# A change to a kernel

A Trainium2 kernel in Tile for eight cores. Each change is traced through the code before it is run; then its result is given, and at the end why.

## The inputs

From the reference program:

~~~python
D_MODEL = 1024
BATCH = 1
SEQ = 512
DEPTH = 1
D_MIX = D_MODEL
HEAD_DIM = 64
D_POOL = D_MIX // 4
D_CONV = D_MIX // 4
D_NSA = D_MIX // 2
N_POOL_GROUPS = 4
POOL_GROUP = D_POOL // N_POOL_GROUPS
POOL_WINDOWS = (2, 4, 8, 16)
CONV_WIDTH = 3
N_HEADS = D_NSA // HEAD_DIM
N_KV = 2
GROUP = N_HEADS // N_KV
D_KV = N_KV * HEAD_DIM
CMP_BLOCK = 32
CMP_STRIDE = 16
CMP_HIDDEN = 128
SLC_BLOCK = 64
N_SELECT = 16
N_LOCAL = 2
WINDOW = 512
Q_BLOCK = 128
N_BUCKETS = 32
MAX_DISTANCE = 128
ALPHA = (2 * DEPTH) ** 0.25
BETA = (8 * DEPTH) ** -0.25
LN_EPS = 1e-5
NEG = -1e30
FORCED = 1e9
PROJ_SIZES = (D_POOL, D_POOL,
              D_CONV, D_CONV, D_CONV, D_CONV,
              D_NSA, D_KV, D_KV, D_KV, D_KV, D_KV, D_KV, 3 * N_HEADS, D_NSA)
D_PROJ = sum(PROJ_SIZES)
kernel_name = 'hymba_pool_conv_nsa_deepnorm'
_drawn_inputs = setup_float32
def setup_float32(seed: int = 0) -> dict:
    key = jax.random.key(0)
    ks = jax.random.split(key, 16)
    f = jnp.float32
    nrm = lambda k, s: jax.random.normal(k, s, f)
    return {
        'x': nrm(ks[0], (BATCH, SEQ, D_MODEL)),
        'w_in': nrm(ks[1], (DEPTH, D_MODEL, D_PROJ)) * D_MODEL ** -0.5,
        'w_out': nrm(ks[2], (DEPTH, D_MIX, D_MODEL)) * (D_MIX ** -0.5 * BETA),
        'pool_w': nrm(ks[3], (DEPTH, N_POOL_GROUPS, POOL_GROUP, POOL_GROUP)) * POOL_GROUP ** -0.5,
        'pool_scale': 1.0 + 0.1 * nrm(ks[4], (DEPTH, D_POOL)),
        'conv_w': nrm(ks[5], (DEPTH, CONV_WIDTH, D_CONV)) * CONV_WIDTH ** -0.5,
        'cmp_pe_k': 0.1 * nrm(ks[6], (DEPTH, CMP_BLOCK, HEAD_DIM)),
        'cmp_w1_k': nrm(ks[7], (DEPTH, CMP_BLOCK * HEAD_DIM, CMP_HIDDEN)) * (CMP_BLOCK * HEAD_DIM) ** -0.5,
        'cmp_w2_k': nrm(ks[8], (DEPTH, CMP_HIDDEN, HEAD_DIM)) * (2.0 * CMP_HIDDEN ** -0.5),
        'cmp_pe_v': 0.1 * nrm(ks[9], (DEPTH, CMP_BLOCK, HEAD_DIM)),
        'cmp_w1_v': nrm(ks[10], (DEPTH, CMP_BLOCK * HEAD_DIM, CMP_HIDDEN)) * (CMP_BLOCK * HEAD_DIM) ** -0.5,
        'cmp_w2_v': nrm(ks[11], (DEPTH, CMP_HIDDEN, HEAD_DIM)) * (2.0 * CMP_HIDDEN ** -0.5),
        'rel_bias': 0.5 * nrm(ks[12], (N_BUCKETS, N_HEADS)),
        'ln_g': 1.0 + 0.02 * nrm(ks[13], (DEPTH, D_MODEL)),
        'ln_b': 0.02 * nrm(ks[14], (DEPTH, D_MODEL)),
    }
def setup_float32(seed=0):
    import zlib
    import numpy as np
    out = dict(_drawn_inputs(seed))
    spreads = {}
    factors = {'pool_scale': 4.648,
     'cmp_pe_k': 25.372,
     'cmp_pe_v': 5.549,
     'rel_bias': 3.026,
     'ln_g': 7.517,
     'ln_b': 7.879}
    for name, (base, spread) in spreads.items():
        noise = np.random.default_rng([zlib.crc32(name.encode()), seed]).standard_normal(out[name].shape)
        drawn = base * np.exp(spread * noise) if base else spread * noise
        out[name] = __import__('jax').numpy.asarray(drawn.astype(out[name].dtype))
    for name, factor in factors.items():
        out[name] = (out[name] * factor).astype(out[name].dtype)
    return out
def setup_inputs():
    return {k: jnp.asarray(v).astype(jnp.bfloat16) for k, v in setup_float32(0).items()}
~~~

## The kernel

This version passes the check below.

~~~python
import math
import ml_dtypes
import numpy as np
import concourse.bass as bass
from concourse import mybir
from concourse.libnrt import (
    PhysicalAddress,
    get_dma_mask_from_physical,
    logical_to_physical_core_id,
)
BF = mybir.dt.bfloat16
F32 = mybir.dt.float32
ACT = mybir.ActivationFunctionType
ALU = mybir.AluOpType
ALPHA = 2.0 ** 0.25
NEG = -1e30
VLEN = 640 + 992
def input_shard_spec():
    all8 = ("core_a", "core_b", "hbm")
    return {
        "pool_w": (None, ("core_a", "core_b"), None, "hbm"),
        "pool_scale": (None, all8),
        "conv_w": (None, None, all8),
        "rel_bias": (None, all8),
        "cmp_w1_k": (None, ("core_b", "hbm"), None),
        "cmp_w1_v": (None, ("core_b", "hbm"), None),
        "cmp_pe_k": (None, ("core_b", "hbm"), None),
        "cmp_pe_v": (None, ("core_b", "hbm"), None),
    }
def _bucket(n):
    n = max(n, 0)
    if n < 16:
        return n
    v = np.float32(np.log(np.float32(n) / np.float32(16.0)))
    large = 16 + int(np.float32(v / np.float32(math.log(8.0))) * np.float32(16))
    return min(large, 31)
def _onehot():
    oh = np.zeros((33, VLEN), np.float32)
    for i in range(640):
        d = 511 - i
        oh[_bucket(d) if d >= 0 else 32, i] = 1.0
    for i in range(992):
        d = i - 511
        oh[_bucket(d) if d >= 0 else 32, 640 + i] = 1.0
    return oh.astype(ml_dtypes.bfloat16)
class Route:
    def __init__(self, arm, rank):
        logical = arm.logical - arm.logical % 8 + rank
        phys = logical_to_physical_core_id(logical, arm.node_id_4, trn_type="TRN2")
        pa = PhysicalAddress.from_phys(phys)
        self.pnc, self.rid = pa.pnc, pa.rid
        self.mask = get_dma_mask_from_physical(arm.pa.phys, phys)
def _engines(mask, taken, n):
    free = [e for e in range(16) if (mask & ~taken) >> e & 1][:n]
    assert len(free) == n
    return sum(1 << e for e in free)
def _sends(arm, items, n):
    taken, out = 0, []
    for rank, src, dst, sem in items:
        r = Route(arm, rank)
        m = _engines(r.mask, taken, n)
        taken |= m
        out.append(bass.RemoteDMATransfer(
            dma_engine_mask=m, srcs=[src],
            dsts=[bass.Dst(dst, rid=r.rid, pnc=r.pnc, write_sem=sem.sem)],
            alu_op=bass.HOSTGEN_ALU_COPY))
    return out
def kernel(tc, ins, outs):
    nc = tc.nc
    x, w_in, w_out, out = ins["x"][0], ins["w_in"][0], ins["w_out"][0], outs[0][0]
    POOL = [mybir.EngineType.Pool]
    onehot_d = nc.inline_tensor(_onehot(), name="onehot_const")
    p = np.arange(128)
    pair_d = nc.inline_tensor((0.25 * (p[:, None] % 32 == p[None, :] % 32)).astype(np.float32), name="pair_const")
    hi = np.float32(ml_dtypes.bfloat16(ALPHA))
    al = np.zeros((64, 32), np.float32)
    al[np.arange(32), np.arange(32)] = hi
    al[np.arange(32) + 32, np.arange(32)] = np.float32(ALPHA) - hi
    alpha_d = nc.inline_tensor(al.astype(ml_dtypes.bfloat16), name="alpha_const")
    band = np.zeros((8, 128, 3, 128), np.float32)
    for c in range(8):
        w = (2, 4, 8, 16)[c // 2]
        d = p[None, :] - p[:, None]
        inside = (d >= 0) & (d < w)
        eye = (d == 0).astype(np.float32)
        band[c, :, 0] = inside / np.minimum(p + 1, w)[None, :] - eye
        band[c, :, 1] = inside / w - eye
        d = d + 128
        band[c, :, 2] = ((d >= 0) & (d < w)) / w
    band_d = nc.inline_tensor((0.5 * band).astype(ml_dtypes.bfloat16), name="band_const")
    vec_d = nc.dram_tensor("bias_vec", [VLEN], BF)
    w_r = w_in.rearrange("(k p) c -> p k c", p=128)
    with (
        tc.sbuf_pool(name="sb", bufs=1) as sb,
        tc.sbuf_pool(name="wk", bufs=8) as wk,
        tc.psum_pool(name="ps", bufs=1) as ps,
        tc.manual_schedule(),
    ):
        def bank(name, shape=(128, 512), dt=F32, tag="bank", bufs=4):
            return ps.tile(list(shape), dt, name=name, tag=tag, bufs=bufs)
        onehot = sb.tile([33, VLEN], BF, name="onehot")
        relb = sb.tile([33, 1], BF, name="relb")
        pe = sb.tile([8, 128], BF, name="pe")
        xs = [sb.tile([128, 1024], BF, name=f"xs{n}") for n in range(4)]
        w1 = sb.tile([128, 8, 128], BF, name="w1")
        w2 = sb.tile([128, 8, 99], BF, name="w2")
        w3 = sb.tile([128, 8, 128], BF, name="w3")
        w4 = sb.tile([128, 8, 128], BF, name="w4")
        def wload(dst, lo, n, off):
            nc.sync.dma_start(out=dst[:, :, lo:lo + n], in_=w_r[:, :, bass.ds(off, n)])
        def xload(eng, n):
            eng.dma_start(out=xs[n][:], in_=x[n * 128:(n + 1) * 128, :])
        nc.vector.memset(relb[:], NEG)
        xload(nc.scalar, 0)
        nc.scalar.dma_start(out=relb[0:32, :], in_=ins["rel_bias"][:, :])
        nc.scalar.dma_start(out=onehot[:], in_=onehot_d[:, :])
        xload(nc.scalar, 1)
        pid_s = nc.sync.partition_id()
        j = pid_s % 4
        g = pid_s // 4
        nz = (j + 3) // 4
        offa = j * 128 + nz * 128 + g * 64 + 2048
        offb = j * 128 + nz * 256 + g * 64 + 2176
        wload(w1, 0, 64, offa)
        wload(w1, 64, 64, offb)
        xload(nc.sync, 2)
        xload(nc.sync, 3)
        ident = sb.tile([128, 128], BF, name="ident")
        flip = sb.tile([128, 128], BF, name="flip")
        valid = sb.tile([128, 4], F32, name="valid")
        zero = sb.tile([128, 512], BF, name="zero")
        warm = sb.tile([128, 1], F32, name="warm")
        fin = sb.tile([128, 2, 8, 256], BF, name="fin")
        nc.vector.memset(warm[:], 0.0)
        nc.vector.memset(ident[:], 1.0)
        nc.vector.memset(flip[:], 1.0)
        nc.vector.memset(valid[:], 1.0)
        nc.vector.memset(zero[:].bitcast(F32), 0.0)
        nc.gpsimd.dma_start(out=pe[:, 0:64], in_=ins["cmp_pe_k"][0])
        nc.gpsimd.dma_start(out=pe[:, 64:128], in_=ins["cmp_pe_v"][0])
        nc.gpsimd.affine_select(out=ident[:], in_=ident[:], pattern=[[1, 128]], compare_op=ALU.is_equal, fill=0.0, base=0, channel_multiplier=-1)
        nc.gpsimd.affine_select(out=flip[:], in_=flip[:], pattern=[[1, 128]], compare_op=ALU.is_equal, fill=0.0, base=-127, channel_multiplier=1)
        nc.gpsimd.affine_select(out=valid[:], in_=valid[:], pattern=[[128, 4]], compare_op=ALU.is_ge, fill=0.0, base=-31, channel_multiplier=1)
        nc.scalar.activation(warm[:], warm[:], ACT.Exp)
        V = sb.tile([128, 4, 2, 65], BF, name="V")
        nc.gpsimd.memset(V[:, :, :, 64:65], 1.0)
        vc = sb.tile([31, 65], BF, name="vc")
        nc.gpsimd.memset(vc[:, 64:65], 1.0)
        half = sb.tile([128, 1], F32, name="half")
        nc.gpsimd.memset(half[:], -0.5)
        eps = sb.tile([128, 2], F32, name="eps")
        nc.gpsimd.memset(eps[:, 0:1], 0.0)
        nc.gpsimd.memset(eps[:, 1:2], 1e-5)
        u = sb.tile([128, 514], BF, name="u")
        nc.gpsimd.memset(u[64:96, 0:2], 0.0)
        junk = bank("junk", tag="o", bufs=2)
        def idle(n, t=junk):
            for _ in range(n):
                nc.tensor.matmul(t[:], lhsT=zero[:, 0:128], rhs=zero[:], start=True, stop=True)
        kvl = sb.tile([128, 512], BF, name="kvl")
        xT = sb.tile([128, 2, 8, 256], BF, name="xT")
        def xturn(n):
            h, c = n // 2, n % 2 * 128
            pa = bank(f"pxa{n}", (128, 5, 128), BF, tag="pt", bufs=2)
            pb = bank(f"pxb{n}", (128, 3, 128), BF)
            for k in range(8):
                to = pa[:, k, :] if k < 5 else pb[:, k - 5, :]
                nc.tensor.transpose(to, xs[n][:, k * 128:(k + 1) * 128], ident[:])
            nc.vector.tensor_copy(xT[:, h, 0:5, c:c + 128], pa[:])
            nc.scalar.copy(xT[:, h, 5:8, c:c + 128], pb[:])
        def proj(w, m, name, h=None, ks=range(8), p=None, **where):
            if p is None:
                p = bank(name, (128, 512) if h is None else (128, 256), **where)
            for k in ks:
                rhs = xT[:, :, k, :] if h is None else xT[:, h, k, :]
                nc.tensor.matmul(p[0:m, :], lhsT=w[:, k, :], rhs=rhs, start=(k == 0), stop=(k == 7))
            return p
        kT = [sb.tile([128, 256], BF, name=f"kT{h}") for h in range(2)]
        vT = [sb.tile([128, 256], BF, name=f"vT{h}") for h in range(2)]
        kvmine = sb.tile([128, 512], BF, name="kvmine")
        hall = sb.tile([128, 4, 62], F32, name="hall")
        yall = sb.tile([128, 2, 8, 32], BF, name="yall")
        idle(5)
        xturn(0)
        seg = VLEN // 4
        pv = bank("pvec")
        for a in range(4):
            nc.tensor.matmul(pv[a * 32:a * 32 + 32, 0:seg], lhsT=relb[:].to_broadcast([33, 32]), rhs=onehot[:, a * seg:(a + 1) * seg], start=True, stop=True)
        vec = sb.tile([128, seg], BF, name="vec")
        nc.scalar.copy(vec[:], pv[:, 0:seg])
        nc.sync.dma_start(out=vec_d[:].rearrange("(a n) -> a n", a=4), in_=vec[0:128:32, :])
        ppe = bank("ppe", (128, 8), BF)
        nc.tensor.transpose(ppe[:], pe[:], ident[0:8, 0:8])
        nc.vector.tensor_copy(kvl[:, 496:504], ppe[:])
        xturn(1)
        every = [kT[0][:], kT[1][:], vT[0][:], vT[1][:], kvl[:], hall[:], yall[:], fin[:]]
        with tc.collective(replica_groups=[list(range(8))], shared_outs=every, sems=9) as cc:
            sc, ska, skb, sv, sh, sya, syb, sfa, sfb = cc.sems
            def send_kv(h):
                for arm in tc.SwitchCoreId(POOL, n=256):
                    me = arm.logical % 8
                    g0, jj = me - me % 4, me % 4
                    if jj == 3:
                        cc.wait_entry_barrier(synchronizes=every[:5])
                        continue
                    items = []
                    for r in range(4):
                        if jj == 0:
                            lo, hi = (256 * h - 8 * r * h, 256 - 8 * r + 232 * h + 8 * r * h)
                            items.append((g0 + r, kvmine[:, lo + 8 * r:hi + 8 * r], kvl[:, lo:hi], sc))
                        elif jj == 1:
                            items.append((g0 + r, kvmine[:, h * 256:h * 256 + 256], kT[h][:], (ska, skb)[h]))
                        else:
                            items.append((g0 + r, kvmine[:, h * 256:h * 256 + 256], vT[h][:], sv))
                    cc.remote_dma_fused(_sends(arm, items, 4))
            p1 = proj(w1, 128, "p1a", 0)
            nc.scalar.copy(kvmine[:, 0:256], p1[:])
            send_kv(0)
            xturn(2)
            xturn(3)
            p1 = proj(w1, 128, "p1b", 1)
            nc.vector.tensor_copy(kvmine[:, 256:512], p1[:])
            send_kv(1)
            cc.wait_inc(ska, 4, acquire=[kT[0][:]])
            cc.wait_inc(skb, 4, acquire=[kT[1][:]])
            cc.wait_inc(sv, 8, acquire=[vT[0][:], vT[1][:]])
            cc.wait_inc(sc, 8, acquire=[kvl[:]])
            wload(w2, 0, 64, pid_s * 64 + 1536)
            wload(w2, 64, 32, pid_s * 32 + 1024)
            wload(w2, 96, 3, pid_s * 3 + 2816)
            tbr = sb.tile([128, 512], BF, name="tbr")
            tbc = sb.tile([31, 512], BF, name="tbc")
            nc.sync.dma_start(out=tbr[:], in_=bass.AP(vec_d, 0, [[1, 128], [1, 512]]))
            nc.sync.dma_start(out=tbc[:], in_=bass.AP(vec_d, 640, [[16, 31], [1, 512]]))
            wc = sb.tile([128, 8, 128], BF, name="wc")
            nc.sync.dma_start(out=wc[0:64], in_=ins["cmp_w1_k"][0].rearrange("(l d) h -> d l h", d=64))
            nc.sync.dma_start(out=wc[64:128], in_=ins["cmp_w1_v"][0].rearrange("(l d) h -> d l h", d=64))
            gate_a = sb.tile([1, 2], BF, name="gate_a")
            nc.sync.dma_start(out=gate_a[:], in_=kvmine[0:1, 256:258])
            wload(w4, 0, 64, (pid_s // 2) * 64)
            wload(w4, 64, 32, pid_s * 32 + 768)
            wload(w4, 96, 32, pid_s * 32 + 512)
            convw = sb.tile([128, 3], BF, name="convw")
            with nc.allow_non_contiguous_dma(reason="96 values"):
                nc.gpsimd.dma_start(out=convw[64:96, :], in_=ins["conv_w"][0].rearrange("k c -> c k"))
            w2c = sb.tile([128, 128], BF, name="w2c")
            nc.gpsimd.dma_start(out=w2c[:, 0:64], in_=ins["cmp_w2_k"][0])
            nc.gpsimd.dma_start(out=w2c[:, 64:128], in_=ins["cmp_w2_v"][0])
            poolw = sb.tile([64, 32], BF, name="poolw")
            nc.gpsimd.dma_start(out=poolw[:], in_=ins["pool_w"][0, 0])
            pscb = sb.tile([64, 32], BF, name="pscb")
            nc.gpsimd.dma_start(out=pscb[:], in_=ins["pool_scale"][:, :].to_broadcast([64, 32]))
            cwf = sb.tile([128, 3], F32, name="cwf")
            nc.gpsimd.tensor_scalar(cwf[64:96, :], convw[64:96, :], 4.0, None, ALU.mult)
            q2 = sb.tile([99, 512], BF, name="q2")
            qd = sb.tile([128, 512], BF, name="qd")
            tb = sb.tile([128, 512], BF, name="tb")
            p20 = proj(w2, 99, "p20", 0)
            ptb = bank("ptb")
            nc.tensor.matmul(ptb[:], lhsT=flip[:], rhs=tbr[:], start=True, stop=True)
            p21 = proj(w2, 99, "p21", 1, ks=range(4), tag="o", bufs=2)
            nc.scalar.mul(q2[:, 0:256], p20[0:99, :], 0.125)
            nc.vector.tensor_copy(qd[64:128, 0:256], q2[0:64, 0:256])
            nc.vector.tensor_copy(tb[:, 256:512], ptb[:, 256:512])
            gate = sb.tile([128, 4, 3], F32, name="gate")
            S, PT, pTs, os_ = {}, {}, {}, {}
            def qk(i):
                w = (i + 1) * 128
                for b in range(2):
                    r = slice(b * 64, b * 64 + 64)
                    S[i, b] = bank(f"s{i}{b}")
                for lo in range(0, w, 256):
                    n = min(256, w - lo)
                    for b in range(2):
                        r = slice(b * 64, b * 64 + 64)
                        nc.tensor.matmul(S[i, b][:, lo:lo + n], lhsT=(q2, qd)[b][r, i * 128:w], rhs=kT[lo // 256][r, 0:n], start=True, stop=True)
            def softmax_one(i, b):
                w = (i + 1) * 128
                e = wk.tile([128, 512], F32, name="e")
                nm = wk.tile([128, 1], F32, name="nm")
                nc.vector.tensor_tensor_reduce(e[:, 0:w], S[i, b][:, 0:w], tb[:, 384 - i * 128:512], -1.0, 3e38, ALU.add, ALU.min, nm[:])
                PT[i, b] = wk.tile([128, 512], BF, name="pr")
                nc.scalar.activation(PT[i, b][:, 0:w], e[:, 0:w], ACT.Exp, bias=nm[:], scale=-1.0)
            def softmax(i):
                for b in range(2):
                    softmax_one(i, b)
            def transposes(i, tag="pt", bufs=2):
                pts = []
                for b in range(2):
                    pts.append(bank(f"pt{i}{b}", (128, 512), BF, tag=tag, bufs=bufs))
                    for k in range(i + 1):
                        ks = slice(k * 128, (k + 1) * 128)
                        nc.tensor.transpose(pts[b][:, ks], PT[i, b][:, ks], ident[:])
                    pTs[i, b] = wk.tile([128, 512], BF, name=f"pT{b}")
                return pts
            def pcopy(i, pts, b, dve=None):
                w = (i + 1) * 128
                if b == 0 if dve is None else dve:
                    nc.vector.tensor_copy(pTs[i, b][:, 0:w], pts[b][:, 0:w])
                else:
                    nc.scalar.copy(pTs[i, b][:, 0:w], pts[b][:, 0:w])
            def oview(ch):
                return os_[ch][:, 0:390].rearrange("p (i b d) -> p i b d", i=2, b=3)
            def values(i):
                o = oview(i // 2)
                for b in range(2):
                    for k in range(i + 1):
                        nc.tensor.matmul(o[:, i % 2, b + 1, :], lhsT=pTs[i, b][:, k * 128:(k + 1) * 128], rhs=V[:, k, b, :], start=(k == 0), stop=(k == i))
            def values_c(i):
                ch = i // 2
                if ch not in os_:
                    os_[ch] = bank(f"o{ch}", tag="o", bufs=2)
                nc.tensor.matmul(oview(ch)[:, i % 2, 0, :], lhsT=p1T[:, i * 128:(i + 1) * 128], rhs=vc[:], start=True, stop=True)
            def inverse(ch):
                wgt = wk.tile([128, 2, 3], F32, name="wgt")
                nc.vector.reciprocal(wgt[:], oview(ch)[:, :, :, 64])
                return wgt
            def gated(ch, wgt):
                nc.vector.tensor_tensor(wgt[:], wgt[:], gate[:, 2 * ch:2 * ch + 2, :], ALU.mult)
            def weigh(ch, wgt):
                o = oview(ch)
                on = wk.tile([128, 2, 3, 64], BF, name="on")
                nc.vector.tensor_tensor(on[:], o[:, :, :, 0:64], wgt[:].unsqueeze(3).to_broadcast([128, 2, 3, 64]), ALU.mult)
                return on
            def turn(ch, on):
                oT = bank(f"oT{ch}", (64, 256), tag="pt", bufs=2)
                for i in range(2):
                    for b in range(3):
                        nc.tensor.matmul(oT[:, i * 128:(i + 1) * 128], lhsT=on[:, i, b, :], rhs=ident[:], start=(b == 0), stop=(b == 2))
                return oT
            yT = sb.tile([128, 512], BF, name="yT")
            qk(0)
            proj(w2, 99, "p21", 1, ks=range(4, 8), p=p21)
            softmax(0)
            nc.scalar.mul(q2[:, 256:512], p21[0:99, :], 0.125)
            qk(1)
            nc.vector.tensor_copy(tb[:, 0:256], ptb[:, 0:256])
            softmax(1)
            nc.vector.tensor_copy(qd[64:128, 256:512], q2[0:64, 256:512])
            hk = bank("hk", (128, 64))
            hv = bank("hv", (128, 64))
            for l in range(8):
                for h, b in ((hk, 0), (hv, 64)):
                    nc.tensor.matmul(h[:, 0:32], lhsT=wc[b:b + 64, l, :], rhs=kvl[b:b + 64, l:l + 497:16], start=(l == 0), stop=(l == 7))
            part = sb.tile([128, 2, 31], F32, name="part")
            for b, h in enumerate((hk, hv)):
                nc.vector.tensor_scalar(part[:, b, :], h[:, 0:31], h[:, 31:32], None, ALU.add)
            pts = transposes(0)
            pcopy(0, pts, 0, False)
            pcopy(0, pts, 1, False)
            qk(2)
            qk(3)
            for arm in tc.SwitchCoreId(POOL, n=256):
                me = arm.logical % 8
                g0, jj = me - me % 4, me % 4
                src = part[:].rearrange("p b n -> p (b n)")
                cc.remote_dma_fused(_sends(arm, [(g0 + r, src, hall[:, jj, :], sh) for r in range(4)], 4))
            cc.wait_inc(sh, 16, acquire=[hall[:]])
            nc.gpsimd.tensor_tensor(poolw[:], poolw[:], pscb[:], ALU.mult)
            wload(w3, 0, 64, pid_s * 64 + 2840)
            gate_b = sb.tile([1, 2], F32, name="gate_b")
            nc.sync.dma_start(out=gate_b[:], in_=part[0:1, 0, 0:2])
            wload(w3, 64, 32, pid_s * 32 + 256)
            wload(w3, 96, 32, pid_s * 32 + 1280)
            bandt = sb.tile([128, 3, 128], BF, name="bandt")
            nc.sync.dma_start(out=bandt[:], in_=band_d[bass.ds(pid_s, 1)].rearrange("a p k t -> p (a k) t"))
            xr = sb.tile([64, 2, 1024], BF, name="xr")
            x_h = x.rearrange("(h t) c -> t h c", h=2)
            for d in range(2):
                nc.sync.dma_start(out=xr[d * 32:d * 32 + 32], in_=x_h[bass.ds(pid_s * 32, 32)])
            wo = sb.tile([128, 8, 1024], BF, name="wo")
            for q in range(4):
                rs = slice(q * 2, q * 2 + 2)
                nc.sync.dma_start(out=wo[0:64, rs], in_=w_out[512 + q * 128:640 + q * 128].rearrange("(r p) c -> p r c", p=64))
                nc.sync.dma_start(out=wo[64:96, rs], in_=w_out[q * 64:q * 64 + 64].rearrange("(r p) c -> p r c", p=32))
                nc.sync.dma_start(out=wo[96:128, rs], in_=w_out[256 + q * 64:320 + q * 64].rearrange("(r p) c -> p r c", p=32))
            gb = sb.tile([128, 2, 256], BF, name="gb")
            for v, name in enumerate(("ln_g", "ln_b")):
                for q in range(4):
                    nc.sync.dma_start(out=gb[q * 32:q * 32 + 32, v, :], in_=ins[name][:, q * 256:(q + 1) * 256].to_broadcast([32, 256]))
            pairt = sb.tile([128, 128], F32, name="pairt")
            nc.gpsimd.dma_start(out=pairt[:], in_=pair_d[:, :])
            alpha = sb.tile([64, 32], BF, name="alpha")
            nc.gpsimd.dma_start(out=alpha[:], in_=alpha_d[:, :])
            softmax(2)
            pvtg = bank("pvt", (128, 1024), BF, tag="o", bufs=2)
            pvt = pvtg[:, 0:512].rearrange("p (k c) -> p k c", k=4)
            pg = pvtg[:, 512:544].bitcast(F32).rearrange("p (i c) -> p i c", i=4)[:, :, 0:3]
            for i in range(4):
                nc.tensor.matmul(pg[:, i, :], lhsT=q2[96:99, i * 128:(i + 1) * 128], rhs=ident[96:99, 96:99], start=True, stop=True)
            for k in range(4):
                nc.tensor.transpose(pvt[:, k, :], vT[k // 2][:, k % 2 * 128:k % 2 * 128 + 128], ident[:])
            pt1 = transposes(1)
            softmax_one(3, 0)
            p4 = proj(w4, 128, "p4", tag="o", bufs=2)
            hz = sb.tile([128, 62], F32, name="hz")
            nc.vector.tensor_reduce(hz[:], hall[:].rearrange("p j f -> p f j"), mybir.AxisListType.X, ALU.add)
            ht = sb.tile([128, 62], F32, name="ht")
            nc.scalar.activation(ht[:], hz[:], ACT.Tanh, scale=0.5)
            nc.scalar.activation(gate[:], pg, ACT.Tanh, scale=4.0)
            nc.gpsimd.tensor_scalar(gate[:], gate[:], 1.0, None, ALU.add)
            nc.gpsimd.tensor_tensor(gate[:, :, 0], gate[:, :, 0], valid[:], ALU.mult)
            softmax_one(3, 1)
            pcopy(1, pt1, 1)
            hs = sb.tile([128, 62], BF, name="hs")
            nc.vector.scalar_tensor_tensor(hs[:], ht[:], 1.0, hz[:], ALU.add, ALU.mult)
            nc.vector.tensor_copy(V[:, :, :, 0:64], pvt.rearrange("p k (b d) -> p k b d", b=2))
            pcopy(1, pt1, 0)
            pkv = bank("pkv", (128, 256))
            nc.tensor.matmul(pkv[0:64, 0:31], lhsT=w2c[:, 0:64], rhs=hs[:, 0:31], start=True, stop=True)
            nc.tensor.matmul(pkv[0:31, 64:128], lhsT=hs[:, 31:62], rhs=w2c[:, 64:128], start=True, stop=True)
            pv4 = sb.tile([128, 512], BF, name="pv4")
            nc.scalar.copy(pv4[:], p4[:])
            kcT = sb.tile([64, 31], BF, name="kcT")
            nc.vector.tensor_scalar(kcT[:], pkv[0:64, 0:31], 0.5, None, ALU.mult)
            nc.vector.tensor_scalar(vc[:, 0:64], pkv[0:31, 64:128], 0.5, None, ALU.mult)
            s1 = bank("s1", (128, 4, 32))
            for i in range(4):
                nc.tensor.matmul(s1[:, i, 0:31], lhsT=tbc[:, i * 128:(i + 1) * 128], rhs=flip[0:31, 97:128], start=(i == 0), stop=False)
            for i in range(4):
                nc.tensor.matmul(s1[:, i, 0:31], lhsT=q2[0:64, i * 128:(i + 1) * 128], rhs=kcT[:], start=False, stop=(i == 3))
            pt2 = transposes(2)
            for i in range(4):
                nc.tensor.matmul(pkv[:, 128 + i * 32:160 + i * 32], lhsT=pv4[0:64, i * 128:(i + 1) * 128], rhs=poolw[:], start=True, stop=True)
            m1 = sb.tile([128, 4], F32, name="m1")
            nc.vector.tensor_reduce(m1[:], s1[:, :, 0:31], mybir.AxisListType.X, ALU.max)
            e1 = sb.tile([128, 4, 31], F32, name="e1")
            nc.vector.tensor_tensor(e1[:], s1[:, :, 0:31], m1[:].unsqueeze(2).to_broadcast([128, 4, 31]), ALU.subtract)
            pr1 = sb.tile([128, 4, 31], BF, name="pr1")
            nc.scalar.activation(pr1[:], e1[:], ACT.Exp)
            vw = sb.tile([128, 128], BF, name="vw")
            nc.scalar.copy(vw[:], pkv[:, 128:256])
            pcopy(2, pt2, 0)
            pcopy(2, pt2, 1)
            nc.vector.tensor_tensor(u[64:96, 2:514], pv4[64:96, :], q2[64:96, :], ALU.mult)
            yv = sb.tile([128, 512], BF, name="yv")
            cv = sb.tile([128, 512], F32, name="cv")
            cb = sb.tile([128, 512], F32, name="cb")
            nc.scalar.mul(cv[64:96, :], u[64:96, 0:512], cwf[64:96, 0:1])
            nc.gpsimd.tensor_scalar(cb[96:128, :], u[64:96, 1:513], cwf[64:96, 1:2], None, ALU.mult)
            p3a = proj(w3, 128, "p3a", 0, ks=range(4))
            p3b = bank("p3b", (128, 256))
            pt3 = transposes(3, "bank", 4)
            pcopy(3, pt3, 0)
            pcopy(3, pt3, 1)
            pp1 = bank("pp1", (31, 512), BF, tag="pt", bufs=2)
            for i in range(4):
                nc.tensor.transpose(pp1[:, i * 128:(i + 1) * 128], pr1[:, i, :], ident[:])
            p1T = sb.tile([31, 512], BF, name="p1T")
            nc.vector.tensor_copy(p1T[:], pp1[:])
            nc.vector.scalar_tensor_tensor(cv[96:128, :], u[64:96, 2:514], cwf[64:96, 2:3], cv[64:96, :], ALU.mult, ALU.add)
            for lo in (0, 256):
                nc.gpsimd.tensor_tensor(cb[96:128, lo:lo + 256], cv[96:128, lo:lo + 256], cb[96:128, lo:lo + 256], ALU.add)
                nc.gpsimd.tensor_tensor(yv[96:128, lo:lo + 256], cb[96:128, lo:lo + 256], pv4[96:128, lo:lo + 256], ALU.mult)
            pp = bank("pp", tag="pt", bufs=2)
            for i in range(4):
                blk = slice(i * 128, (i + 1) * 128)
                nc.tensor.matmul(pp[64:96, blk], lhsT=vw[:, i * 32:i * 32 + 32], rhs=bandt[:, min(i, 1), :], start=True, stop=(i == 0))
                if i:
                    nc.tensor.matmul(pp[64:96, blk], lhsT=vw[:, i * 32 - 32:i * 32], rhs=bandt[:, 2, :], start=False, stop=True)
            nc.scalar.copy(yv[64:96, :], pp[64:96, :])
            proj(w3, 128, "p3a", 0, ks=range(4, 8), p=p3a)
            zth = sb.tile([128, 512], BF, name="zth")
            zs = sb.tile([128, 512], BF, name="zs")
            blks = [slice(ch * 256, (ch + 1) * 256) for ch in range(2)]
            def half_tanh(ch, p):
                nc.scalar.activation(zth[:, blks[ch]], p[:], ACT.Tanh, scale=0.5)
            def silu(ch, p):
                blk = blks[ch]
                nc.vector.scalar_tensor_tensor(zs[:, blk], zth[:, blk], 1.0, p[:], ALU.add, ALU.mult)
            def join(ch, oT):
                blk = blks[ch]
                nc.scalar.mul(yv[0:64, blk], oT[:], 0.25)
                nc.vector.tensor_tensor(yT[:, blk], yv[:, blk], zs[:, blk], ALU.mult)
            for i in range(4):
                values_c(i)
            for i in range(4):
                values(i)
            proj(w3, 128, "p3b", 1, p=p3b)
            half_tanh(0, p3a)
            half_tanh(1, p3b)
            wgt0 = inverse(0)
            silu(0, p3a)
            gated(0, wgt0)
            wgt1 = inverse(1)
            on0 = weigh(0, wgt0)
            gated(1, wgt1)
            on1 = weigh(1, wgt1)
            oT0 = turn(0, on0)
            join(0, oT0)
            silu(1, p3b)
            oT1 = turn(1, on1)
            join(1, oT1)
            pys = []
            for ch in range(2):
                pys.append(bank(f"py{ch}", (128, 256), tag="o", bufs=2))
                for q in range(4):
                    nc.tensor.matmul(pys[ch][q * 32:q * 32 + 32, :], lhsT=alpha[:], rhs=xr[:, ch, q * 256:(q + 1) * 256], start=True, stop=False)
            for ch, sem in ((0, sya), (1, syb)):
                inc = cc.remote_dma_broadcast_einops(yall[:, ch], yT[:, ch * 256:(ch + 1) * 256].rearrange("p (s f) -> p s f", s=8), remote_sem=sem, rearrange="R p S f -> S p R f")
                cc.wait_inc(sem, inc, acquire=[yall[:, ch]])
            for ch in range(2):
                for r in range(8):
                    for q in range(4):
                        nc.tensor.matmul(pys[ch][q * 32:q * 32 + 32, :], lhsT=yall[:, ch, r, :], rhs=wo[:, r, q * 256:(q + 1) * 256], start=False, stop=(r == 7))
            psts, mus, rstds, bss, rgs = [], [], [], [], []
            def spread(ch):
                bss.append(sb.tile([128, 6], F32, name=f"bs{ch}"))
                nc.vector.bn_stats(bss[ch][:], pys[ch][:])
            def gather(ch):
                st = sb.tile([128, 2], F32, name=f"st{ch}")
                nc.vector.bn_aggr(st[:], bss[ch][:])
                nc.vector.scalar_tensor_tensor(st[:, 1:2], st[:, 0:1], st[:, 0:1], st[:, 1:2], ALU.mult, ALU.add)
                psts.append(bank(f"pst{ch}", (128, 2)))
                nc.tensor.matmul(psts[ch][:], lhsT=pairt[:], rhs=st[:], start=True, stop=True)
            def centre(ch):
                mu = sb.tile([128, 2], F32, name=f"mu{ch}")
                nc.vector.tensor_tensor(mu[:], psts[ch][:], eps[:], ALU.add)
                var = sb.tile([128, 1], F32, name=f"var{ch}")
                nc.vector.scalar_tensor_tensor(var[:], mu[:, 0:1], mu[:, 0:1], mu[:, 1:2], ALU.mult, ALU.subtract, reverse1=True)
                rstds.append(sb.tile([128, 1], F32, name=f"rstd{ch}"))
                nc.gpsimd.tensor_tensor(rstds[ch][:], var[:], half[:], ALU.pow)
                mus.append(mu)
            def shift(ch):
                mu = mus[ch]
                rgs.append(sb.tile([128, 256], F32, name=f"rg{ch}"))
                nc.vector.scalar_tensor_tensor(rgs[ch][:], pys[ch][:], mu[:, 0:1], gb[:, 0, :], ALU.subtract, ALU.mult)
            spread(0)
            gather(0)
            spread(1)
            centre(0)
            gather(1)
            for ch in range(2):
                if ch:
                    centre(1)
                shift(ch)
                rs = fin[:, ch, 0, :]
                nc.vector.scalar_tensor_tensor(rs, rgs[ch][:], rstds[ch][:], gb[:, 1, :], ALU.mult, ALU.add)
                sem = (sfa, sfb)[ch]
                for arm in tc.SwitchCoreId(POOL, n=256):
                    me = arm.logical % 8
                    if me == 0:
                        cc.wait_inc(sem, 56, acquire=[fin[:, ch]])
                    else:
                        cc.remote_dma_fused(_sends(arm, [(0, rs, fin[:, ch, me, :], sem)], 8))
        out_r = out.rearrange("(c r t) (q f) -> c q t r f", c=2, t=32, q=4)
        for arm in tc.SwitchCoreId([mybir.EngineType.SP, mybir.EngineType.Activation], n=256):
            if arm.logical % 8 == 0:
                for ch in range(2):
                    for q in range(4):
                        (nc.sync, nc.scalar)[q % 2].dma_start(out=out_r[ch, q], in_=fin[q * 32:q * 32 + 32, ch])
~~~

## The check

Each version is built for the chip and then run in the instruction-level simulator with its race detector on. The run must end, and the outputs must be finite and agree with the reference within bounds. A version can fail by a data race, a semaphore race, a deadlock, NaN or inf, wrong values, a read of memory that it has not written, or a refusal by the build. The simulator fills memory that was never written with NaN and refuses most reads of bytes that still belong to an earlier tile. Tile gives a tile its slot at its first write; tiles of one tag take their slots in the order in which the code first writes them, while other ready work may be reordered; a deadlock over slots is found when the kernel is built. The race detector takes semaphore waits and drains, with what follows from them, as order. Queue order serves between TensorE's matmuls and transposes, except in the row-tile case below; on another engine it does not order a compute instruction's write after an earlier compute instruction's read, whatever the distance. It also counts as data races, when nothing orders them, two engines on one PSUM bank and 32-partition quadrant, reads included; two matmuls from different row tiles of one tiling mode into one bank and quadrant; and two Pool instructions in which different Q7 cores both read or both write the same 16 partitions, the cores being counted from each operand's start partition. A wait on an engine's compute instruction covers its earlier compute instructions. Most reads of SBUF or PSUM bytes last written under another tensor's name are refused, padding included.

## Change 1, to the kernel above

~~~diff
--- before.py
+++ after.py
@@ -232,14 +232,17 @@
             tbc = sb.tile([31, 512], BF, name="tbc")
             nc.sync.dma_start(out=tbr[:], in_=bass.AP(vec_d, 0, [[1, 128], [1, 512]]))
             nc.sync.dma_start(out=tbc[:], in_=bass.AP(vec_d, 640, [[16, 31], [1, 512]]))
+            wload(w4, 0, 64, (pid_s // 2) * 64)
+            wload(w4, 64, 32, pid_s * 32 + 768)
+            gate_a = sb.tile([1, 2], BF, name="gate_a")
+            nc.sync.dma_start(out=gate_a[:], in_=kvmine[0:1, 256:258])
+            wload(w4, 96, 32, pid_s * 32 + 512)
             wc = sb.tile([128, 8, 128], BF, name="wc")
             nc.sync.dma_start(out=wc[0:64], in_=ins["cmp_w1_k"][0].rearrange("(l d) h -> d l h", d=64))
             nc.sync.dma_start(out=wc[64:128], in_=ins["cmp_w1_v"][0].rearrange("(l d) h -> d l h", d=64))
-            gate_a = sb.tile([1, 2], BF, name="gate_a")
-            nc.sync.dma_start(out=gate_a[:], in_=kvmine[0:1, 256:258])
-            wload(w4, 0, 64, (pid_s // 2) * 64)
-            wload(w4, 64, 32, pid_s * 32 + 768)
-            wload(w4, 96, 32, pid_s * 32 + 512)
+            wload(w3, 0, 64, pid_s * 64 + 2840)
+            wload(w3, 64, 32, pid_s * 32 + 256)
+            wload(w3, 96, 32, pid_s * 32 + 1280)
             convw = sb.tile([128, 3], BF, name="convw")
             with nc.allow_non_contiguous_dma(reason="96 values"):
                 nc.gpsimd.dma_start(out=convw[64:96, :], in_=ins["conv_w"][0].rearrange("k c -> c k"))
@@ -337,6 +340,13 @@
             nc.vector.tensor_copy(tb[:, 0:256], ptb[:, 0:256])
             softmax(1)
             nc.vector.tensor_copy(qd[64:128, 256:512], q2[0:64, 256:512])
+            pts = transposes(0)
+            pcopy(0, pts, 0, False)
+            pcopy(0, pts, 1, False)
+            p4 = proj(w4, 128, "p4", ks=range(1), tag="o", bufs=2)
+            qk(2)
+            qk(3)
+            softmax_one(2, 0)
             hk = bank("hk", (128, 64))
             hv = bank("hv", (128, 64))
             for l in range(8):
@@ -345,11 +355,7 @@
             part = sb.tile([128, 2, 31], F32, name="part")
             for b, h in enumerate((hk, hv)):
                 nc.vector.tensor_scalar(part[:, b, :], h[:, 0:31], h[:, 31:32], None, ALU.add)
-            pts = transposes(0)
-            pcopy(0, pts, 0, False)
-            pcopy(0, pts, 1, False)
-            qk(2)
-            qk(3)
+            proj(w4, 128, "p4", ks=range(1, 8), p=p4)
             for arm in tc.SwitchCoreId(POOL, n=256):
                 me = arm.logical % 8
                 g0, jj = me - me % 4, me % 4
@@ -357,11 +363,8 @@
                 cc.remote_dma_fused(_sends(arm, [(g0 + r, src, hall[:, jj, :], sh) for r in range(4)], 4))
             cc.wait_inc(sh, 16, acquire=[hall[:]])
             nc.gpsimd.tensor_tensor(poolw[:], poolw[:], pscb[:], ALU.mult)
-            wload(w3, 0, 64, pid_s * 64 + 2840)
             gate_b = sb.tile([1, 2], F32, name="gate_b")
             nc.sync.dma_start(out=gate_b[:], in_=part[0:1, 0, 0:2])
-            wload(w3, 64, 32, pid_s * 32 + 256)
-            wload(w3, 96, 32, pid_s * 32 + 1280)
             bandt = sb.tile([128, 3, 128], BF, name="bandt")
             nc.sync.dma_start(out=bandt[:], in_=band_d[bass.ds(pid_s, 1)].rearrange("a p k t -> p (a k) t"))
             xr = sb.tile([64, 2, 1024], BF, name="xr")
@@ -382,7 +385,7 @@
             nc.gpsimd.dma_start(out=pairt[:], in_=pair_d[:, :])
             alpha = sb.tile([64, 32], BF, name="alpha")
             nc.gpsimd.dma_start(out=alpha[:], in_=alpha_d[:, :])
-            softmax(2)
+            softmax_one(2, 1)
             pvtg = bank("pvt", (128, 1024), BF, tag="o", bufs=2)
             pvt = pvtg[:, 0:512].rearrange("p (k c) -> p k c", k=4)
             pg = pvtg[:, 512:544].bitcast(F32).rearrange("p (i c) -> p i c", i=4)[:, :, 0:3]
@@ -392,31 +395,33 @@
                 nc.tensor.transpose(pvt[:, k, :], vT[k // 2][:, k % 2 * 128:k % 2 * 128 + 128], ident[:])
             pt1 = transposes(1)
             softmax_one(3, 0)
-            p4 = proj(w4, 128, "p4", tag="o", bufs=2)
             hz = sb.tile([128, 62], F32, name="hz")
             nc.vector.tensor_reduce(hz[:], hall[:].rearrange("p j f -> p f j"), mybir.AxisListType.X, ALU.add)
             ht = sb.tile([128, 62], F32, name="ht")
             nc.scalar.activation(ht[:], hz[:], ACT.Tanh, scale=0.5)
             nc.scalar.activation(gate[:], pg, ACT.Tanh, scale=4.0)
+            pv4 = sb.tile([128, 512], BF, name="pv4")
+            nc.scalar.copy(pv4[:], p4[:])
             nc.gpsimd.tensor_scalar(gate[:], gate[:], 1.0, None, ALU.add)
             nc.gpsimd.tensor_tensor(gate[:, :, 0], gate[:, :, 0], valid[:], ALU.mult)
             softmax_one(3, 1)
             pcopy(1, pt1, 1)
             hs = sb.tile([128, 62], BF, name="hs")
             nc.vector.scalar_tensor_tensor(hs[:], ht[:], 1.0, hz[:], ALU.add, ALU.mult)
-            nc.vector.tensor_copy(V[:, :, :, 0:64], pvt.rearrange("p k (b d) -> p k b d", b=2))
-            pcopy(1, pt1, 0)
+            nc.vector.tensor_tensor(u[64:96, 2:514], pv4[64:96, :], q2[64:96, :], ALU.mult)
+            p3a = proj(w3, 128, "p3a", 0, ks=range(4))
             pkv = bank("pkv", (128, 256))
             nc.tensor.matmul(pkv[0:64, 0:31], lhsT=w2c[:, 0:64], rhs=hs[:, 0:31], start=True, stop=True)
             nc.tensor.matmul(pkv[0:31, 64:128], lhsT=hs[:, 31:62], rhs=w2c[:, 64:128], start=True, stop=True)
-            pv4 = sb.tile([128, 512], BF, name="pv4")
-            nc.scalar.copy(pv4[:], p4[:])
             kcT = sb.tile([64, 31], BF, name="kcT")
             nc.vector.tensor_scalar(kcT[:], pkv[0:64, 0:31], 0.5, None, ALU.mult)
             nc.vector.tensor_scalar(vc[:, 0:64], pkv[0:31, 64:128], 0.5, None, ALU.mult)
+            nc.vector.tensor_copy(V[:, :, :, 0:64], pvt.rearrange("p k (b d) -> p k b d", b=2))
+            pcopy(1, pt1, 0)
             s1 = bank("s1", (128, 4, 32))
             for i in range(4):
                 nc.tensor.matmul(s1[:, i, 0:31], lhsT=tbc[:, i * 128:(i + 1) * 128], rhs=flip[0:31, 97:128], start=(i == 0), stop=False)
+            proj(w3, 128, "p3a", 0, ks=range(4, 8), p=p3a)
             for i in range(4):
                 nc.tensor.matmul(s1[:, i, 0:31], lhsT=q2[0:64, i * 128:(i + 1) * 128], rhs=kcT[:], start=False, stop=(i == 3))
             pt2 = transposes(2)
@@ -432,14 +437,12 @@
             nc.scalar.copy(vw[:], pkv[:, 128:256])
             pcopy(2, pt2, 0)
             pcopy(2, pt2, 1)
-            nc.vector.tensor_tensor(u[64:96, 2:514], pv4[64:96, :], q2[64:96, :], ALU.mult)
             yv = sb.tile([128, 512], BF, name="yv")
             cv = sb.tile([128, 512], F32, name="cv")
             cb = sb.tile([128, 512], F32, name="cb")
             nc.scalar.mul(cv[64:96, :], u[64:96, 0:512], cwf[64:96, 0:1])
             nc.gpsimd.tensor_scalar(cb[96:128, :], u[64:96, 1:513], cwf[64:96, 1:2], None, ALU.mult)
-            p3a = proj(w3, 128, "p3a", 0, ks=range(4))
-            p3b = bank("p3b", (128, 256))
+            p3b = proj(w3, 128, "p3b", 1, ks=range(4))
             pt3 = transposes(3, "bank", 4)
             pcopy(3, pt3, 0)
             pcopy(3, pt3, 1)
@@ -459,7 +462,7 @@
                 if i:
                     nc.tensor.matmul(pp[64:96, blk], lhsT=vw[:, i * 32 - 32:i * 32], rhs=bandt[:, 2, :], start=False, stop=True)
             nc.scalar.copy(yv[64:96, :], pp[64:96, :])
-            proj(w3, 128, "p3a", 0, ks=range(4, 8), p=p3a)
+            proj(w3, 128, "p3b", 1, ks=range(4, 8), p=p3b)
             zth = sb.tile([128, 512], BF, name="zth")
             zs = sb.tile([128, 512], BF, name="zs")
             blks = [slice(ch * 256, (ch + 1) * 256) for ch in range(2)]
@@ -476,7 +479,6 @@
                 values_c(i)
             for i in range(4):
                 values(i)
-            proj(w3, 128, "p3b", 1, p=p3b)
             half_tanh(0, p3a)
             half_tanh(1, p3b)
             wgt0 = inverse(0)
~~~

### Trace

1. Hunks in order.
- Hunk 1: the `w4` loads, `gate_a` and the `wc` loads change order on the sync queue; the three `w3` loads move up.
- Hunk 2: `transposes(0)`, its two `pcopy` calls, `p4` with `ks=range(1)` (tag "o"), `qk(2)`, `qk(3)` and `softmax_one(2, 0)` now precede `hk`/`hv` (tag "bank").
- Hunk 3: the old place is emptied; `p4` is finished with `ks=range(1, 8)`.
- Hunk 4: the old `w3` loads go.
- Hunk 5: `softmax(2)` becomes `softmax_one(2, 1)`.
- Hunk 6: the old `p4` goes; `pv4`, `u` and the first half of `p3a` move up; the `V` copy and a `pcopy` move down; the second half of `p3a` sits inside the `s1` group.
- Hunks 7 to 9: the old `u` line goes; `p3b` is written in two halves, earlier.

2. DMA moves. `w3` and `w4` are allocated at the top, and no earlier tile's bytes are reused under those names. `gate_a` still reads `kvmine[0:1, 256:258]`, written by the vector copy before `send_kv(1)`. The loads after it do not feed that copy. This closes.

3. Is `p4` legal in two pieces? `proj(..., ks=range(1), ...)` gives k=0 with start=True and stop=False; `range(1, 8)` gives start=False, with stop at k=7. The column width is 512 fp32, one bank. Between the pieces only "bank" tiles are written in PSUM, so no other start clears its bits. No other start clears the bits of `p3a` either, split 4+4 around `pkv` and part of `s1`, or of `p3b`, split 4+4 around `pt3`.

4. Tag "o", two slots: `junk`, `p21`, `p4`, `pvtg`, `o0`, `o1`, `py0`, `py1`. `p4` needs one slot; `junk` is finished. `pvtg` needs `p21`, whose reader `nc.scalar.mul(q2[:, 256:512], ...)` stands earlier. `o0` and `o1` follow the copy to `pv4` and the reads of `pvtg`. This tag closes.

5. Tag "pt", two slots: `pt00` and `pt01` are copied by `pcopy(0, ...)` before `pt10` and `pt11`. Those are copied by both `pcopy(1, ...)` calls before `transposes(2)`, the moved one included. This tag closes too.

6. Tag "bank", `bufs=4`. New order of first writes: `p20`, `ptb`, `s00`, `s01`, `s10`, `s11`, `s20`, `s21`, `s30`, `s31`, `hk`, `hv`, `p3a`, `pkv`, `s1`, `p3b`, `pt30`, `pt31`. When `s20`..`s31` are written, `softmax(0)` and `softmax(1)` stand before them, so four slots come free and all four are taken. Next, `softmax_one(2, 0)` reads `s20` and frees one, which goes to `hk`. Where does `hv` get its slot? The occupants are `s21`, `s30`, `s31` and `hk`.

7. The readers of those four: `s21` is read by `softmax_one(2, 1)`, `s30` and `s31` by `softmax_one(3, 0)` and `softmax_one(3, 1)`, all later in the code; `hk` is read by `nc.vector.tensor_scalar(part[:, b, :], h[:, 0:31], ...)`. At l=0 the tensor queue issues `hk`, then `hv`, before any l=1 matmul. So `hk` cannot be completed until `hv` has a bank. On the vector engine the `part` operation for `hk` stands before `softmax_one(2, 1)`, and the Trainium skill describes that queue as strict FIFO. The circle: `hv` l=0 waits for `s21`; `s21` waits for `softmax_one(2, 1)`; that stands behind `part`; `part` waits for `hk` l=7, behind `hv` l=0.

8. Was this so before? The old order was `s10`, `s11`, `hk`, `hv`, `s20`..`s31`: `hk` and `hv` took slots freed by `softmax(0)`, and `s30`, `s31` took theirs after `part`. Each release stood earlier in the code, so the change creates the circle. Could a scheduler lift the ready `softmax_one(2, 1)` above `part`? If it did, `hv` would get a bank. But the kernel enters `tc.manual_schedule()`, which points to code order on each engine; its details are not printed.

9. Remaining places. `u` reads `pv4` and `q2`, both written earlier by the scalar engine. `p3a`, `pkv`, `s1` and `p3b` fit four banks once all softmaxes are read; `pt30` and `pt31` take `pkv` and `s1` after `vw`, `m1` and `e1`. `V` and `vc` are complete before `values` and `values_c`. `gate` and `V` read the `pvtg` bank on two engines, which Tile serialises by bank. No second fault appears.

10. Ranking: the only fault found is the slot circle at `hv`, certain if code order holds and absent only if `softmax_one(2, 1)` is moved ahead. The forecast is a deadlock over the "bank" slots, found at the build.

Verdict before the run: it deadlocks (chance of passing: 30 in 100).

### Result

The version deadlocked.

~~~text
concourse.bass_interp.DeadlockException: Deadlock detected!
Tile hv_886 (needed by I-888, InstMatmult from kernel.py::354) is waiting for a slot of tag 'bank' of pool 'ps' (bufs=4); all of that tag's slots are held by hk_885, s21_869, s30_874, s31_875.
If the tiles on a line above must be live at the same time, raise bufs= for their tag or give some of them another tag.
Core 0, ins I-889, InstMatmult from kernel.py::354 deadlocked waiting for instruction I-888, InstMatmult from kernel.py::354 to start in instruction I-889
Core 0, ins I-890, InstMatmult from kernel.py::354 deadlocked waiting for instruction I-889, InstMatmult from kernel.py::354 to start in instruction I-890
Core 0, ins I-894, InstMatmult from kernel.py::354 deadlocked waiting for instruction I-892, InstMatmult from kernels/tile_own_c
~~~

## Trying a fix

Step 7 already found this circle: hv_886 at line 354 lacks a bank because hk_885, s21_869, s30_874 and s31_875 hold all four. The repair must free s21 before `part`; one early `softmax(2)` does so and keeps the other moves. The message's last line is cut.

~~~diff
--- before.py
+++ after.py
@@ -347,5 +347,5 @@
             qk(2)
             qk(3)
-            softmax_one(2, 0)
+            softmax(2)
             hk = bank("hk", (128, 64))
             hv = bank("hv", (128, 64))
@@ -386,5 +386,4 @@
             alpha = sb.tile([64, 32], BF, name="alpha")
             nc.gpsimd.dma_start(out=alpha[:], in_=alpha_d[:, :])
-            softmax_one(2, 1)
             pvtg = bank("pvt", (128, 1024), BF, tag="o", bufs=2)
             pvt = pvtg[:, 0:512].rearrange("p (k c) -> p k c", k=4)
~~~

With both readers ahead of `part`, `hk` and `hv` take the slots of `s20` and `s21`. Then `p3a` and `pkv` take those of `hk` and `hv`, `s1` and `p3b` those of `s30` and `s31`, and `pt30` and `pt31` those of `pkv` and `s1`. Each release stands earlier in the code. The eight `e`, `nm` and `pr` tiles still fit `bufs=8`. The remaining risk is a race or deadlock among the other moves that the first fault hid; none was found. Chance of passing: 86 in 100.

The patched version passed the check.

The run confirms that the patched version builds and passes the check; it was not run on a chip. The patch cures the fault. It gives up the split of `softmax(2)`, so `part` now stands behind one more reduction.

"The repair must free s21 before `part`" is false: freeing `s30` or `s31` there would also serve, or finishing and reading `hk` before `hv` is first written.

## Why change 1 failed

The rule comes from the message and the check's text: a tile takes its slot at its first write, and a tag has no more than `bufs` slots. A release helps only if it does not depend on the write that waits for the slot.

In the first kernel `hk`, `hv` and `part` all came before `qk(2)`, so every release stood earlier in the code than the first write that needed it. Change 1 put `qk(2)` and `qk(3)` before `hk` and `hv`, with only the read of `s20` between them, so `hv` found no free slot.

On a chip. The build stops while the instructions are being ordered, so no program exists and nothing reaches a chip.

The trace in hindsight. The forecast before the run was right. Steps 6 and 7 decided it, and both hold.

Step 10 is false in "absent only if `softmax_one(2, 1)` is moved ahead": either `softmax_one(3, ...)` ahead of `part` would also free a slot.

Step 8's "took slots freed by `softmax(0)`" is a guess, since the slot assignment is not printed. Its doubt whether a scheduler lifts a later softmax is settled: no lift rescued the build. The patched version, in which the code itself puts that softmax ahead of `part`, passed.

To carry over. When a change moves the first writes or the reads of tiles of one tag, list the slot holders at each first write and check that at least one of them can be released by accesses that do not depend, through data, slots or the order of an engine's queue, on the instruction waiting for the slot.
